# A change to a kernel

A Trainium2 kernel in raw Bass. Each change is traced through the code before it is run; then its result is given, and at the end why.

## The inputs

From the reference program:

~~~python
D_MODEL = 1024
BATCH = 1
SEQ = 128
DEPTH = 2
DEC_BATCH = 1
DEC_SEQ = 256
PAST_LEN = 128
GRID_W = 64
C_CONV = 256
CONV_W = 31
C_FNO = 256
FNO_GROUPS = 4
FNO_GW = C_FNO // FNO_GROUPS
N_HEADS = 8
HEAD_DIM = 64
C_RWKV = N_HEADS * HEAD_DIM
G_RANK = 128
W_RANK = 64
A_RANK = 64
N_DIR = 2
N_BRANCH = 3
D_FF = 2816
N_EXPERTS = 8
TOP_K = 2
D_FF_E = 1408
N_DENSE = (DEPTH + 1) // 2
N_MOE = DEPTH // 2
RMS_EPS = 1e-6
LN_EPS = 1e-5
GN_EPS = 64e-5
OFF_CONV = 0
OFF_FNO = OFF_CONV + 2 * C_CONV
OFF_RWKV = OFF_FNO + C_FNO
N_SHIFT = 3 * C_RWKV + G_RANK + N_DIR * (W_RANK + A_RANK)
OFF_GATE = OFF_RWKV + N_SHIFT
D_IN = OFF_GATE + N_BRANCH * D_MODEL
kernel_name = "hybrid_conv_fnet_rwkv7_diffusion_step"
~~~

The reference program's inputs, by name, type and shape:

~~~text
x_prompt: float32 [1, 128, 1024]
x_sample: float32 [1, 256, 1024]
state_rwkv: float32 [1, 2, 2, 8, 64, 64]
c: float32 [1, 1024]
c_ctx: float32 [1024]
norm1: float32 [2, 1024]
norm2: float32 [2, 1024]
w_ada: float32 [2, 1024, 6144]
b_ada: float32 [2, 6144]
w_in: float32 [2, 1024, 5760]
dw_w: float32 [2, 31, 256]
dw_b: float32 [2, 256]
conv_ln_g: float32 [2, 256]
conv_ln_b: float32 [2, 256]
w_conv_out: float32 [2, 256, 1024]
w_fno_out: float32 [2, 256, 1024]
shift_mu: float32 [2, 1920]
g_up: float32 [2, 128, 512]
dec_w0: float32 [2, 2, 512]
dec_up: float32 [2, 2, 64, 512]
iclr_a0: float32 [2, 2, 512]
iclr_up: float32 [2, 2, 64, 512]
k_k: float32 [2, 512]
k_a: float32 [2, 512]
r_k: float32 [2, 8, 64]
gn_g: float32 [2, 512]
gn_b: float32 [2, 512]
w_rwkv_out: float32 [2, 512, 1024]
w_o: float32 [2, 1024, 1024]
ffn_w_gate: float32 [1, 1024, 2816]
ffn_w_up: float32 [1, 1024, 2816]
ffn_w_down: float32 [1, 2816, 1024]
w_router: float32 [1, 1024, 8]
b_router: float32 [1, 8]
moe_w_gate: float32 [1, 8, 1024, 1408]
moe_w_up: float32 [1, 8, 1024, 1408]
moe_w_down: float32 [1, 8, 1408, 1024]
final_norm: float32 [1024]
~~~

## The kernel

This version passes the check below. Parts that the changes do not touch are left out, as marked.

~~~python
from contextlib import ExitStack
import numpy as np
import concourse.bass as bass
from concourse import mybir
P = 128
DM, DEPTH = 1024, 2
TP, TS = 128, 256
T = TP + TS
SEG = ((0, TP), (TP, T))
KD = DM // P
GRID, CONV_W = 64, 31
CC, CF, CR = 256, 256, 512
# ... lines 13 to 24 left out
NE, DE, KE = 8, 1408, 11
# ... lines 26 to 30 left out
E_PIECES += [("moe_w_down", k, 1, 0, DM) for k in range(KE - 1)]
E_PIECES += [("moe_w_down", KE - 1, 1, h * DM // 2, DM // 2) for h in range(2)]
# ... lines 33 to 35 left out
assert NPC % E_RAW == 0 and NPC % E_PARTS == 0
# ... lines 37 to 88 left out
    at, n = {}, 0
    for k, v in tables().items():
        at[k] = (n, v.shape[1])
# ... lines 92 to 137 left out
def build(nc, dram, outs, marks):
    yp, ys, new_state = outs
    tcol, ncols = table_columns()
    with ExitStack() as ctx:
# ... lines 142 to 146 left out
        def cut(name, start, n):
            used[name] = (start, start + n)
            assert start + n <= TOTAL, (name, start + n)
            return nc.alloc_sbuf_tensor_at(name, [P, n], F32, offset=base + 4 * start, align_bytes=4)[:, :]
# ... lines 151 to 164 left out
        pc = cut("pc", o, 24).rearrange("p (m c) -> p m c", m=NM); o += 24
        stat = cut("stat", o, 96); o += 96
        hT = cut("hT", o, KD * T).rearrange("p (k t) -> p k t", k=KD); o += KD * T
        low_end = o
        second = cut("second", o, ncols - n_first); o += ncols - n_first
        RING, SLOT = 6, 4 * 256
        ring = [cut(f"ring{i}", o + i * SLOT, SLOT) for i in range(RING)]; o += RING * SLOT
        low = cut("low", o, 3 * CR).rearrange("p (w c) -> p w c", w=3); o += 3 * CR
        z = cut("z", o, NZ * T).rearrange("p (m t) -> p m t", m=NZ)
        rows = cut("rows", o, 4 * P).rearrange("p (g c) -> p g c", g=4)
        crow = cut("crow", o + 4 * P, P)
        o += NZ * T
        cvT = cut("cvT", o, 2 * T).rearrange("p (m t) -> p m t", m=2); o += 2 * T
        fnT = cut("fnT", o, 2 * T).rearrange("p (m t) -> p m t", m=2); o += 2 * T
        kk = cut("kk", o, NM * T).rearrange("p (m t) -> p m t", m=NM); o += NM * T
        ffn_at = o
        AR = cut("AR", o, 2 * NM * T).rearrange("p (m c k t) -> p m c k t", m=NM, c=NC_, k=2)
        o += 2 * NM * T
        BK = cut("BK", o, 2 * NM * T).rearrange("p (k m t) -> p k m t", k=2, m=NM)
        Tt = cut("Tt", o, 24 * C).rearrange("p (c h w) -> p c h w", c=NCP, h=NH)
        inv = cut("inv", o + 24 * C, 24 * C).rearrange("p (c h w) -> p c h w", c=NCP, h=NH)
        U = cut("U", o + 24 * C, 24 * C).rearrange("p (c h w) -> p c h w", c=NCP, h=NH)
        yT = cut("yT", o, NM * T).rearrange("p (m t) -> p m t", m=NM)
        o += 2 * NM * T
        S1 = cut("S1", o, 24 * 256).rearrange("p (c h w) -> p c h w", c=NCP, h=NH)
        tmp4 = [cut(f"tmp{i}", o + i * NM * T, NM * T) for i in range(4)]
        ksq = cut("ksq", o + 3 * NM * T, NM * T).rearrange("p (m t) -> p m t", m=NM)
        adas = cut("adas", o + NM * T, NM * T)
        o += 24 * 256
        tok = cut("tok", o, 2 * NCP * CR).rearrange("p (k c w) -> p k c w", k=2, c=NCP)
        dec1, cum1 = cut("dec1", o, NM * T), cut("cum1", o + NM * T, NM * T)
        agn1 = cut("agn1", used["BK"][0], NM * T)
        fno_u = cut("fno_u", o, 2 * T).rearrange("p (m t) -> p m t", m=2)
        fno_z = cut("fno_z", o + 2 * T, NCP * 512).rearrange("p (j m w) -> p j m w", j=NCP, m=2)
        sq = cut("sq", o, KD * T).rearrange("p (k t) -> p k t", k=KD)
        xin = cut("xin", o, 3 * DM).rearrange("p (j d) -> p j d", j=3)
        o += 2 * NCP * CR
        shifted = cut("shifted", o - 2 * T, NM * T).rearrange("p (m t) -> p m t", m=NM)
        gain = cut("gain", o + 2 * T, NM * T)
        vtok = cut("vtok", o, NCP * CR).rearrange("p (c w) -> p c w", c=NCP)
        cq = cut("cq", o, 2 * T).rearrange("p (m t) -> p m t", m=2); o += NCP * CR
        conv_b = cut("conv_b", o + 2 * T, 2 * T).rearrange("p (m t) -> p m t", m=2)
        Y = cut("Y", o, NCP * CR).rearrange("p (c w) -> p c w", c=NCP); o += NCP * CR
        St = cut("St", o, NC_ * 512).rearrange("p (c m v) -> p c m v", c=NC_, m=NM)
        o += NC_ * 512
        Sfin = cut("Sfin", o, 256).rearrange("p (m v) -> p m v", m=NM); o += 256
        XW = o
        Wb = [cut(f"Wb{i}", o + 512 * i, 512) for i in range(2)]
        Xs = [cut(f"Xs{i}", o + 512 * i, 512) for i in range(2)]
        ada_at = {(l, g): cut(f"ada{l}_{g}", o + 512 * (g - 1) if g else used["adas"][0], 512)
                  for l in range(DEPTH) for g in range(3)}
        rs = cut("rs", o, T); o += 1024
        st_in = cut("st_in", o, 512); o += 512
        sout = cut("sout", o, 512); o += 512
        PADW = GRID + 30
        glu = cut("glu", o, 2 * NC_ * PADW).rearrange("p (m r t) -> p m r t", m=2, r=NC_); o += 2 * NC_ * PADW
        fsig = [cut(f"fsig{i}", ffn_at + KF * T + i * T, T) for i in range(3)]
        fprod = [cut(f"fprod{i}", ffn_at + KF * T + (3 + i) * T, T) for i in range(3)]
        assert ffn_at + (KF + 6) * T <= used["tok"][0] and used["kk"][1] - used["z"][0] >= KF * T
        ROUTER = TOTAL - 64 - NE
        assert o <= ROUTER, o
        wrt = cut("wrt", ROUTER, 64).rearrange("p (k e) -> p k e", k=KD)
        brt = cut("brt", ROUTER + 64, 1)
        at_ = lambda name: used[name][0]
        merged = [cut(f"merged{k}", at_("Tt") + (4 + k) * T if k < 4 else at_("kk") + (k - 4) * T, T) for k in range(KD)]
        h_parts = {
            "z": parts("h1", T, KD, at_("AR"), at_("BK")),
            "gate": parts("hg", T, KD, at_("AR"), at_("tok")),
            "ffn": parts("h2", T, KD, at_("tok"), at_("vtok")),
            "merged": parts("merged", T, KD, at_("z"), at_("z") + KD * T),
            "prod": parts("prod", T, KF, at_("z"), ffn_at),
        }
        assert at_("z") + 2 * KD * T <= used["cvT"][1]
        assert used["fno_z"][1] <= at_("shifted") and used["shifted"][1] <= at_("gain") and used["gain"][1] <= at_("conv_b")
        NSLOT = 3
        w_parts = [parts(f"weights{i}", P, 4, at_("St") + 1024 * i, at_("St") + 1024 * i + 512) for i in range(NSLOT)]
        branch_parts = [parts("fnp", T, 2, at_("low"), used["cq"][1]), parts("cvp", T, 2, at_("hT"), at_("hT") + 2 * T),
                        parts("yp", T, NM, at_("hT") + 4 * T, at_("Y"))]
        ring_r = [parts(f"ring{i}", 2 * SLOT // 4, 2, at_(f"ring{i}"))[0].rearrange("p a b -> p (a b)") for i in range(RING)]
        wide = [parts(f"wide{i}", P, 4, at_("hT") + 512 * i)[0] for i in range(3)]
# ... lines 245 to 256 stand in the diff
        wsel = cut("wsel", o, 9).rearrange("p (j w) -> p j w", w=3); o += 9
        wslot = cut("wslot", o, 1); o += 1
        wnext = cut("wnext", o, 1); o += 1
        rows_at = cut("rows_at", o, 1).bitcast(I32); o += 1
        esig = cut("esig", o, 512); o += 512
        lgT = cut("lgT", used["esig"][0], T)
        rt = cut("rt", o, 900); o += 900
        rt_i = rt[:, 560:600].bitcast(I32)
        row_next, row_slot = rt[:, 600:601], rt[:, 601:602].bitcast(I32)
        chosen = cut("chosen", low_end, 6 * DM).rearrange("p (j k d) -> p j k d", j=3, k=2)
        yacc = cut("yacc", used["hT"][0], 3 * DM).rearrange("p (j d) -> p j d", j=3)
        xtok = cut("xtok", used["xT"][0], 3 * DM).rearrange("p (j d) -> p j d", j=3)
        fin_row = cut("fin_row", o, DM); o += DM
        assert o <= E_RAW_AT
        o = E_RAW_AT
        e_raw = [cut(f"e_raw{i}", o + i * DM, DM) for i in range(E_RAW)]; o += E_RAW * DM
        e_w = [[p[:, 0, :] for p in parts(f"e_w{i}", DM, 1, o + 2 * i * DM, o + (2 * i + 1) * DM)] for i in range(E_PARTS)]
        assert o + 2 * E_PARTS * DM <= ROUTER
        BELOW_NORM = min(n for n in range(E_RAW) if used[f"e_raw{n}"][1] > used["sq"][0])
        assert used["e_raw0"][0] >= used["z"][0] + 2 * KD * T
        def tab(name):
            a, n = tcol[name]
            return first[:, a:a + n] if name in FIRST else second[:, a - n_first:a - n_first + n]
        ident, ones, heads, before, iota = (tab(k) for k in ("ident", "ones", "heads", "before", "iota"))
        pair_mask = tab("pair_mask").rearrange("p (d w) -> p d w", d=2)
        level_mask = tab("level_mask").rearrange("p (l w) -> p l w", l=2 * LEVELS)
        time_p = tab("time_p").rearrange("p (j k n) -> p j k n", j=1, k=2)
        time_s = tab("time_s").rearrange("p (j k n) -> p j k n", j=2, k=2)
        eps = {v: tab("eps")[:, i:i + 1] for i, v in enumerate((1e-6, 1e-5, 64e-5))}
        vat = {}
        for l in range(DEPTH):
            for gi, g in enumerate("AB"):
                r = 0
                for name, n in VEC[g]:
                    vat[name, l] = (2 * l + gi, r)
                    r += n
        def v(name, l, i=0, n=1):
            g, r = vat[name, l]
            return vec[:, g, r + i:r + i + n]
        def gsig(i):
            return tmp4[3 if i % 8 >= 4 else 0][:, (i % 4) * T:(i % 4 + 1) * T]
        out_rows = nc.dram_tensor("out_rows", [2 * T + 1, DM], F32, kind="Internal").ap()
        h_rows = nc.dram_tensor("h_rows", [T, DM], F32, kind="Internal").ap()
        sems = {}
        class Sem:
            def __init__(self, name):
                self.h, self.n = ctx.enter_context(nc.semaphore(name)), 0
        def sem(name):
            if name not in sems:
                sems[name] = Sem(name)
            return sems[name]
        def at(name, *key):
            return sem(name).h, marks.get((name,) + key, 1)
        class Counts:
            def __init__(self, steps):
                self.steps = steps
            def up(self, name, *key, by=1):
                s = sem(name)
                s.n += by
                marks[(name,) + key] = s.n
                if by == 1:
                    self.last = (s.h, s.n)
                return s.h, by
            def step(self):
                return self.up(self.steps)
            def read(self, *job):
                name = f"bank_free{marks.get(('bank',) + job, 0)}"
                self.last = at(name, *job)
                return sem(name).h, 1
            def fill(self, *job):
                return self.up(f"bank_full{marks[('bank',) + job]}", *job)
            def latest(self):
                return self.last
        def bank(*job):
            return psum[marks.get(("bank",) + job, 0)]
        def filled(*job):
            return at(f"bank_full{marks.get(('bank',) + job, 0)}", *job)
        def drained(*job):
            return at(f"bank_free{marks.get(('bank',) + job, 0)}", *job)
        blocks = []
        def cols(w, c0, n, k0=0, k=4):
            return w.rearrange("(k p) n -> p k n", p=P)[:, k0:k0 + k, c0:c0 + n], k, n
        def add(key, src, last):
            blocks.append((key, src, last))
        def halves(key, w, c0, n, last):
            for half in range(2):
                add(key + (half,), cols(w, c0, n, 4 * half), last)
        def add_ada(l, chunks):
            for i in chunks:
                for half in range(2):
                    for j in range(2):
                        add(("ada", l, i, half, j), cols(dram["w_ada"][l], 512 * i + 256 * j, 256, 4 * half), ("ada", l, i, half))
        add_ada(0, range(4))
        for l in range(DEPTH):
# ... lines 351 to 357 left out
            for b in BRANCHES:
                w, k = (("w_conv_out", 2), ("w_fno_out", 2), ("w_rwkv_out", 4))[b]
                for i in range(4):
                    add(("bw", l, b, i, 0), cols(dram[w][l], 256 * i, 256, 0, k), ("br", l, b, 2 * i + 1))
                    halves(("gate", l, b, i), dram["w_in"][l], OFF_G + DM * b + 256 * i, 256, ("gate", l, b, 2 * i + 1))
            for i in range(4):
                halves(("wo", l, i), dram["w_o"][l], 256 * i, 256, ("o", l, 2 * i + 1))
            if l % 2 == 0:
# ... lines 366 to 368 left out
                for i in range(KF):
                    add(("fd", l, i), cols(dram["ffn_w_down"][l // 2], 0, DM, i, 1), ("fd", l, i))
# ... lines 371 to 419 left out
        def _(sp):
            S = Counts("sync_step")
            for n, (key, (src, k, w), last) in enumerate(blocks):
                if key == ("z", 0, 3, 0):
                    sp.dma_start(second, dram["tables"][:, n_first:ncols]).then_inc(*S.up("second_in", by=16))
                if key == ("z", 0, 5, 0):
                    sti = st_in.rearrange("p (h k) -> p h k", h=NH)
                    for d in range(2):
                        sp.dma_start(sti[64 * d:64 * d + 64, :, :], dram["state_rwkv"][0, 0, d].rearrange("h v k -> v h k"))\
                            .then_inc(*S.up("st_in", 0, by=16))
                    sp.dma_start(wrt, dram["w_router"][0].rearrange("(k p) e -> p k e", p=P)).then_inc(*S.up("router_in", by=16))
                    sp.dma_start(brt[0:NE, :], dram["b_router"].rearrange("o e -> e o")).then_inc(*S.up("router_in", by=16))
                if key[0] == "z" and key[2:] == (2, 0):
# ... lines 433 to 435 left out
                    for i, src_ in enumerate((dram["dec_up"][l].rearrange("d r c -> (d r) c"),
                                              dram["iclr_up"][l].rearrange("d r c -> (d r) c"), dram["g_up"][l])):
                        sp.dma_start(low[:, i, :], src_).then_inc(*S.up("low_in", l, by=16))
# ... lines 439 to 447 left out
                sp.dma_start(dst, src).then_inc(*S.up(f"block_in{n % RING}", *key, by=16))
# ... lines 449 to 471 left out
            sp.dma_start(chosen, out_rows[1:2 * T + 1, :].rearrange("(j p k) d -> p j k d", j=3, k=2)).then_inc(*S.up("chosen_in", by=16))
            sp.wait_ge(sem("out_stored").h, 16 * 7)
        @block.tensor
        def _(pe):
# ... lines 476 to 953 left out
            def turn_tokens(ks):
                for k in ks:
                    b = begin("htok", k, use=HTOK_BANK[k])
                    for i in range(4):
                        j, kk_ = divmod(4 * k + i, KD)
                        last = transpose(b[:, i * P:(i + 1) * P], hT[:, kk_, j * P:(j + 1) * P])
                    last.then_inc(*E.fill("htok", k))
# ... lines 961 to 1008 left out
            def gather(h, part):
                for j in range(3):
                    last = mm(psum[2 + h][:, :], sel[:, j, :], hT_parts[part][:, j, h * 512:(h + 1) * 512],
                              part + j == 0, part == 1 and j == 2)
                if part == 1:
                    last.then_inc(s("e_gather"), 1)
# ... lines 1015 to 1030 left out
            def scatter(n_):
                j, half = divmod(n_, 2)
# ... lines 1033 to 1044 left out
            for k in range(6):
                pe.wait_ge(*drained("htok", k))
# ... lines 1047 to 1093 left out
        def _(act):
            E = Counts("act_step")
            a = act.activation
            for i, name in enumerate(("c_ctx", "c")):
                act.dma_start(crow[8 * i:8 * i + 8, :], flat(dram[name]).rearrange("(r c) -> r c", c=P))\
                    .then_inc(*E.up("crow_in", by=16))
            act.dma_start(first, dram["tables"][:, 0:n_first]).then_inc(*E.up("first_in", by=16))
            for j in range(3):
                src = dram["x_prompt"][0] if j == 0 else dram["x_sample"][0][(j - 1) * P:j * P, :]
                act.dma_start(xin[:, j, :], src).then_inc(*E.up("x_in", by=16))
            def rows_in(l):
                for g in (2 * l, 2 * l + 1):
                    r = 0
                    for name, n in VEC["AB"[g % 2]]:
                        act.dma_start(rows[r:r + n, g, :], flat(dram[name][l]).rearrange("(r c) -> r c", c=P))\
                            .then_inc(*E.up(f"rows_in{l}", by=16))
                        r += n
            def load_state(l):
                sti = st_in.rearrange("p (h k) -> p h k", h=NH)
                for d in range(2):
                    act.dma_start(sti[64 * d:64 * d + 64, :, :], dram["state_rwkv"][0, l, d].rearrange("h v k -> v h k"))\
                        .then_inc(*E.up("st_in", l, by=16))
            def vectors(l):
                act.wait_ge(*filled("vec", l))
                for g in (2 * l, 2 * l + 1):
                    n = sum(r for _, r in VEC["AB"[g % 2]])
                    ins = a(vec[:, g, 0:n], bank("vec", l)[:, g * P:g * P + n], ACT.Copy)
# ... lines 1121 to 1127 left out
            for k in range(KD):
                act.wait_ge(*filled("xt", k))
                a(xT[:, k, :], bank("xt", k)[:, 0:T], ACT.Copy).then_inc(*E.read("xt", k))
            def ada_copies(l, groups):
                for g in groups:
                    act.wait_ge(*at("block_used", "ada", l, 4 * g + 3, 1))
                    a(ada_at[l, g], psum[4 + g][:, :], ACT.Copy).then_inc(*E.up("ada_copied", l, g))
# ... lines 1135 to 1150 left out
            def root(l, which):
                act.wait_ge(*filled("norm", l, which))
                a(rs[:, 0:3], bank("norm", l, which)[:, 0:3], ACT.Sqrt, bias=eps[1e-6], scale=1.0 / DM)\
                    .then_inc(*E.read("norm", l, which))
            def convert(n):
# ... lines 1156 to 1158 left out
                posted.add(n)
# ... lines 1160 to 1163 left out
                a(w_parts[n % NSLOT][0], raw, ACT.Copy).then_inc(*E.up("rounded_ready", *key))
# ... lines 1165 to 1176 left out
            def rounded(phase, l, g, src):
                a(h_parts[phase][0][:, 2 * g:2 * g + 2, :], src, ACT.Copy).then_inc(*E.up("x_rounded", phase, l, g))
            s = lambda name: sem(name).h
            def e_round(i, n0, n1):
                for n in range(n0, n1):
# ... lines 1182 to 1189 left out
                    a(e_w[n % E_PARTS][0][:, 0:kn * w], e_raw[n % E_RAW][:, 0:kn * w], ACT.Copy).then_inc(s("e_rounded"), 1)
# ... lines 1191 to 1206 left out
            for l in range(DEPTH):
# ... lines 1208 to 1276 left out
                for n, job in enumerate(tiles):
# ... lines 1278 to 1280 left out
                    if job[0] == "z":
                        ins = a(z[:, m, :], src, ACT.Copy)
                    elif m < 2:
                        ins = a(cvT[:, m, :], src, ACT.Copy)
                    elif m < 4:
                        ins = a(conv_b[:, m - 2, :], src, ACT.Sigmoid)
                    else:
                        ins = a(fno_u[:, m - 4, :], src, ACT.Copy)
# ... lines 1289 to 1291 left out
                for j in range(NCP):
                    act.wait_ge(*filled("fno1", l, j))
                    a(fno_z[:, j, :, :], bank("fno1", l, j)[:, :].rearrange("p (m w) -> p m w", m=2), ACT.Copy)\
                        .then_inc(*E.read("fno1", l, j))
                for m in range(2):
                    act.wait_ge(*filled("fno2", l, m))
                    a(fnT[:, m, :], bank("fno2", l, m)[:, 0:T], ACT.Copy).then_inc(*E.read("fno2", l, m))
                for d in range(2):
                    for cp in range(NCP):
                        for i in range(3 if d == 0 else 2):
                            act.wait_ge(*filled("tok", l, d, cp, i))
                            dst = tok[:, i, cp, :] if i < 2 else vtok[:, cp, :]
                            a(dst, bank("tok", l, d, cp, i)[:, :], ACT.Copy).then_inc(*E.read("tok", l, d, cp, i))
                    act.wait_ge(*filled("s0", l, d))
                    act.wait_ge(*at("St_zero", l))
                    for hh in range(2):
                        r = slice(64 * hh, 64 * hh + 64)
                        ins = a(St[r, starts(d)[1], :, r], bank("s0", l, d)[r, 0:256].rearrange("p (m v) -> p m v", m=NM), ACT.Copy)
                    ins.then_inc(*E.read("s0", l, d))
                    for lev in range(1, LEVELS + 1):
                        for u in range(NCP):
                            act.wait_ge(*filled("X", l, d, lev, u))
                            n = 3 * lev + u
                            if n >= 5:
                                act.wait_ge(*filled("D", l, d, *divmod(n - 2, 3)))
                            a(Xs[n % 2], bank("X", l, d, lev, u)[:, :], ACT.Copy).then_inc(*E.read("X", l, d, lev, u))
# ... lines 1318 to 1320 left out
                    for i, step in enumerate(steps(d)):
# ... lines 1322 to 1325 left out
                        a(Wb[i % 2][q, :], bank("W", l, d, i)[q, :], ACT.Copy).then_inc(*E.read("W", l, d, i))
# ... lines 1327 to 1329 left out
                    if d == 0:
                        low_sigmoids(1, 0, range(2, NM))
                        low_sigmoids(1, 1, range(NM))
                        for cp in range(NCP):
# ... lines 1334 to 1336 left out
                            a(Y[:, cp, :], bank("Y", l, d, cp)[:, :], ACT.Copy).then_inc(*E.read("Y", l, d, cp))
# ... lines 1338 to 1342 left out
                    a(so, bank("sf", l, d)[0:64, :], ACT.Copy).then_inc(*E.read("sf", l, d))
                    act.wait_ge(*E.latest())
                    act.dma_start(new_state[0, l, d].rearrange("h v k -> v h k"), so.rearrange("p (h k) -> p h k", h=NH))\
                        .then_inc(*E.up("out_stored", "state", l, d, by=16))
                def branch_rounded(pos, src, g=0):
                    a(branch_parts[pos][0][:, 2 * g:2 * g + 2, :], src, ACT.Copy).then_inc(*E.up("branch_rounded", l, pos, g))
                def branch_convert(pos, m):
# ... lines 1350 to 1354 left out
                    a(high, raw, ACT.Copy).then_inc(*E.up("branch_high", l, pos, m))
# ... lines 1356 to 1362 left out
                for i in range(3 * KD):
# ... lines 1364 to 1369 left out
                    after_ = divmod(i + 1, KD)
# ... lines 1371 to 1384 left out
                        ada_copies(l, (1, 2))
                        act.wait_ge(*at("Y_centred", l))
                        a(tmp4[2].rearrange("p (c w) -> p c w", c=NCP), Y, ACT.Square).then_inc(*E.up("Ysq_ready", l))
                    if i == 3:
                        act.wait_ge(*at("Yvar_ready", l))
                        a(stat[:, 24:48], stat[:, 0:24], ACT.Sqrt, bias=eps[64e-5], scale=1.0 / HD)\
                            .then_inc(*E.up("Ystd_ready", l))
                        act.wait_ge(*filled("cln", l, 1))
                        a(cq[:, 0, :], bank("cln", l, 1)[:, 0:T], ACT.Sqrt, bias=eps[1e-5], scale=1.0 / CC)\
                            .then_inc(*E.read("cln", l, 1))
                    if i == KD - 1:
                        act.wait_ge(*at("cv_ready", l))
                        branch_rounded(1, cvT)
                    if i == 2 * KD - 1:
                        branch_convert(2, 0)
                    if i == 5:
                        act.wait_ge(*at("conv_affine", l))
                        a(cq, cvT, ACT.Sigmoid).then_inc(*E.up("conv_sig", l))
                    if b_ == 2 and m == 1 and l + 1 < DEPTH:
                        for i in range(NM):
                            act.wait_ge(*drained("gup", l, i))
                        ada_copies(l + 1, (0,))
                    if b_ == 2 and m > 0:
                        act.wait_ge(*at("gated", l, 2, m - 1))
                        a(h_parts["merged"][0][:, m - 1, :], merged[m - 1], ACT.Copy).then_inc(*E.up("m_rounded", l, m - 1))
                act.wait_ge(*at("gated", l, 2, KD - 1))
                a(h_parts["merged"][0][:, KD - 1, :], merged[KD - 1], ACT.Copy).then_inc(*E.up("m_rounded", l, KD - 1))
                for m in range(KD):
                    ahead("o", l, m)
                    if m == 4:
                        root_table()
                    if m in (3, 5, 7):
                        i = (m - 3) // 2
                        act.wait_ge(*drained("o", l, 2 * i + 1))
                        square_pair(l, 1, i)
                for m in (6, 7):
                    act.wait_ge(*drained("o", l, m))
                    square_one(l, 1, m)
                if l % 2 == 0:
                    start_phase(("fg", l), ("fu", l), ("fd", l))
                if l == DEPTH - 1:
                    e_round(0, 0, 1)
                root(l, 1)
                if l == DEPTH - 1:
                    a(stat[:, 95:96], eps[1e-6], ACT.Sigmoid)
                    e_round(0, 1, 2)
                act.wait_ge(*at("modA_ready", l, 1))
                modulate(l, 1)
                if l % 2 == 0:
                    for m in range(KF + 1):
                        if m < KF:
                            ahead("fg", l, m)
                            act.wait_ge(*filled("fg", l, m))
                            if m >= 3:
                                act.wait_ge(*drained("fu", l, m - 3))
                            a(fsig[m % 3], bank("fg", l, m)[:, 0:T], ACT.Sigmoid).then_inc(*E.up("fsig_ready", l, m))
                            ahead("fu", l, m)
                        if m > 0:
                            act.wait_ge(*drained("fu", l, m - 1))
                            a(h_parts["prod"][0][:, m - 1, :], fprod[(m - 1) % 3], ACT.Copy)\
                                .then_inc(*E.up("prod_rounded", l, m - 1))
                    root_table()
                    for n in phase_pieces(("fd", l)):
                        convert(n)
            act.wait_ge(*drained("norm_row", DEPTH - 1, 1))
            act.wait_ge(*filled("xtok", 2, 1))
            for j in range(2):
                for half in range(2):
                    a(xtok[:, j, half * 512:(half + 1) * 512], bank("xtok", j, half)[:, :], ACT.Copy)\
                        .then_inc(*E.read("xtok", j, half))
            def round_tokens(ks):
                for k in ks:
                    act.wait_ge(*filled("htok", k))
                    flatk = hT_parts[0].rearrange("p j d -> p (j d)")[:, k * 512:(k + 1) * 512]
                    a(flatk, bank("htok", k)[:, :], ACT.Copy).then_inc(*E.up("htok_rounded", k))
            act.wait_ge(*at("out_stored", "state", DEPTH - 1, 1))
            e_round(0, 2, E_AHEAD)
            round_tokens(range(2))
            act.wait_ge(*at("chosen_ready"))
            for i in range(2):
# ... lines 1465 to 1470 stand in the diff
                    a(hgt0[:, h * 512:(h + 1) * 512], psum[2 + h][:, :], ACT.Copy).then_inc(s("e_hgt"), 1)
            def e_hG_round(i):
                for h in range(2):
                    act.wait_ge(s("e_hT_full"), i * 2 + h + 1)
                    a(hG[0][:, 4 * h:4 * h + 4, :], psum[h][:, :].rearrange("p (k s) -> p k s", k=4), ACT.Copy)\
                        .then_inc(s("e_hG_rounded"), 1)
            e_gathered()
            act.dma_start(fin_row, dram["final_norm"].rearrange("(o d) -> o d", o=1).broadcast_to([P, DM]))\
                .then_inc(*E.up("fin_row_in", by=16))
            e_hG_round(0)
            act.wait_ge(*at("jobs_ready"))
            more = act.value_load(rt_i[0:1, 34:35], min_val=NE - 1, max_val=NJOB - 1)
# ... lines 1483 to 1488 stand in the diff
                for c, (c0, n) in enumerate(CHUNKS):
                    e_round(i, done, CHUNK_PIECES * (c + 1) + E_PARTS - 1)
                    done = CHUNK_PIECES * (c + 1) + E_PARTS - 1
                    act.wait_ge(s("e_used"), i * NPC + E_PARTS + CHUNK_PIECES * (c + 1))
                    act.wait_ge(s("e_prod"), i * 3 + 3 + c)
                    a(esig[:, 0:n], psum[2 * (c % 2)][:, 0:n], ACT.Sigmoid).then_inc(s("e_sig"), 1)
                    if c == 1 and last:
                        act.wait_ge(s("e_selT_full"), 1)
                        a(selT, psum[4][:, 0:3 * P].rearrange("p (j s) -> p j s", j=3), ACT.Copy).then_inc(s("e_selT"), 1)
                    if c == 1:
                        act.wait_ge(s("e_rows_at"), i + 1)
                        a(wslot, wnext, ACT.Copy).then_inc(s("e_wslot"), 1)
                    if c > 0:
                        e_turn(c - 1)
                e_round(i, done, done + 4)
                e_turn(2)
                if not last:
                    e_round(i, done + 4, GATHERED_AT + E_PARTS)
                    e_hG_round(i + 1)
                    e_round(i, GATHERED_AT + E_PARTS, NPC + E_AHEAD)
                else:
                    e_round(i, done + 4, NPC)
                act.wait_ge(s("e_wslot"), i + 1)
                act.wait_ge(s("e_saved"), i + 1)
                act.wait_ge(s("e_used"), i * NPC + E_PARTS + NPC)
                for half in range(2):
                    a((ey[0] if last else ey_row)[:, half * 512:(half + 1) * 512], psum[4 + half][:, :], ACT.Copy, scale=wslot)\
                        .then_inc(s("e_eyr"), 1)
            with act.Fori(0, more) as i:
                job(i, False)
            job(more, True)
            root_table()
            for j in range(3):
                act.wait_ge(*at("y_sum", j))
                a(htok[:, j, :], yacc[:, j, :], ACT.Square, accum_out=stat[:, 84 + j:85 + j]).then_inc(*E.up("y_squared", j))
                act.wait_ge(*at("y_squared", j))
                a(stat[:, 88 + j:89 + j], stat[:, 84 + j:85 + j], ACT.Sqrt, bias=eps[1e-6], scale=1.0 / DM)\
                    .then_inc(*E.up("y_root", j))
            for j in range(3):
                act.wait_ge(*at("y_ready", j))
                dst = yp[0] if j == 0 else ys[0][(j - 1) * P:j * P, :]
                act.dma_start(dst, yacc[:, j, :]).then_inc(*E.up("out_stored", "y", j, by=16))
        @block.vector
        def _(dve):
            E = Counts("dve_step")
            tt, ts, stt = dve.tensor_tensor, dve.tensor_scalar, dve.scalar_tensor_tensor
            M, A, SUB = ALU.mult, ALU.add, ALU.subtract
            dve.memset(condp, 0.0).then_inc(*E.step())
            dve.wait_ge(*E.latest())
            dve.wait_ge(*at("cond_sig"))
            tt(condp[:, :, 0:2], cond, bank("cvec")[:, 0:16].rearrange("p (s k) -> p k s", s=2), M).then_inc(*E.read("cvec"))
            def scaled_x(l, which, g):
                row = bank("norm_row", l, which)[:, 0:T]
                tt(hT[:, 2 * g:2 * g + 2, :], xT[:, 2 * g:2 * g + 2, :],
                   row.rearrange("p (a t) -> p a t", a=1).broadcast_to([P, 2, T]), M)\
                    .then_inc(*(E.up("xn_ready", l, which, g) if g < 3 else E.read("norm_row", l, which)))
            def normed(l, which, meanwhile=None):
                dve.wait_ge(*drained("norm", l, which))
                dve.reciprocal(rs[:, 0:3], rs[:, 0:3]).then_inc(*E.up("rs_ready", l, which))
                dve.wait_ge(*filled("norm_row", l, which))
                if meanwhile:
                    for g in range(4):
                        scaled_x(l, which, g)
                    meanwhile()
                for g in range(4):
                    if not meanwhile:
                        scaled_x(l, which, g)
                    dve.wait_ge(*E.latest())
                    k = 2 * g + 1
                    for s_, (t0, t1) in enumerate(SEG):
                        ins = ts(hT[:, k, t0:t1], hT[:, k, t0:t1], modAs[:, l, which, k, s_:s_ + 1],
                                 mods[:, l, 24 * which + k, s_:s_ + 1], M, A)
                    ins.then_inc(*E.up("h_odd", l, which, g))
                    if meanwhile and g > 0:
                        rest("z", l, g - 1, hT[:, 2 * g - 2:2 * g, :])
                    elif g == 2 and (which == 0 or l % 2 == 0):
                        rest("ffn" if which else "z", l, 1, hT[:, 2:4, :])
            def residual(job, l, gate, which):
                for m in range(KD):
                    src = bank(*job(m)) if job(m)[0] != "fdown" else psum[m]
# ... lines 1569 to 1611 left out
            for l in range(DEPTH):
# ... lines 1613 to 1709 left out
                def taps(n):
                    for i in range(done_taps[0], min(done_taps[0] + n, 2 * CONV_W)):
                        j, m = divmod(i, 2)
# ... lines 1713 to 1965 left out
            def token_rests(ks):
                for k in ks:
                    dve.wait_ge(*at("htok_rounded", k))
                    hi, lo = (p_.rearrange("p j d -> p (j d)")[:, k * 512:(k + 1) * 512] for p_ in hT_parts)
                    tt(lo, bank("htok", k)[:, :], hi.bitcast(F32), SUB).then_inc(*E.read("htok", k))
# ... lines 1971 to 2044 left out
            def add_output(n_):
                j, half = divmod(n_, 2)
# ... lines 2047 to 2120 left out
                for half in range(2):
                    add_output(2 * j + half)
                for half in range(2):
                    y = yacc[:, j, half * 512:(half + 1) * 512]
                    dve.wait_ge(s("e_sc_done"), 2 * j + half + 1)
                    tt(y, y, psum[2 * (j > 0) + half][:, :], M).then_inc(*E.step())
                dve.wait_ge(*E.latest())
                tt(yacc[:, j, :], yacc[:, j, :], xtok[:, j, :], A).then_inc(*E.up("y_sum", j))
            def finished(j):
                dve.wait_ge(*at("y_root", j))
                dve.reciprocal(stat[:, 92 + j:93 + j], stat[:, 88 + j:89 + j]).then_inc(*E.step())
                dve.wait_ge(*E.latest())
                stt(yacc[:, j, :], yacc[:, j, :], stat[:, 92 + j:93 + j], fin_row, M, M).then_inc(*E.up("y_ready", j))
            scaled(0)
            scaled(1)
            finished(0)
            scaled(2)
            finished(1)
            finished(2)
        @block.gpsimd
        def _(pool):
            E = Counts("pool_step")
            def rests(*kinds, first=0, count=None):
                for n in phase_pieces(*kinds)[first:count]:
                    key, _, raw, _ = pieces[n]
                    pool.wait_ge(*at("rounded_ready", *key))
                    wr, wl = w_parts[n % NSLOT]
                    pool.tensor_tensor(wl, raw, wr.bitcast(F32), ALU.subtract).then_inc(*E.up("rest_ready", *key))
            def add_square(l, which, k, m):
                if m % 2:
                    pool.wait_ge(*at("sq_ready", l, which, k // 2))
                else:
                    pool.wait_ge(*E.latest())
                pool.tensor_tensor(sq[:, k, :], sq[:, k, :], sq[:, m, :], ALU.add).then_inc(*E.up("sq_added", l, which, k))
            def x_rests(phase, l):
                for g in (0, 2):
                    pool.wait_ge(*at("x_rounded", phase, l, g))
                    xr, xl = (p[:, 2 * g:2 * g + 2, :] for p in h_parts[phase])
                    pool.tensor_tensor(xl, hT[:, 2 * g:2 * g + 2, :], xr.bitcast(F32), ALU.subtract)\
                        .then_inc(*E.up("x_parts_pool", phase, l, g))
            pool.memset(stat[:, 94:95], 0.0).then_inc(*E.up("zeroed", "stat"))
            for l in range(DEPTH):
                for k, m in ((0, 1), (2, 3), (0, 2), (4, 5)):
                    add_square(l, 0, k, m)
                rests(("z", l), ("cf", l), count=NSLOT)
                if l > 0:
                    x_rests("z", l)
                rests(("z", l), ("cf", l), first=NSLOT)
                pool.wait_ge(*filled("cf", l, 5))
                pool.memset(St, 0.0).then_inc(*E.up("St_zero", l))
                for d in range(2):
                    pool.wait_ge(*filled("pair", l, d, NCP - 1, NH // 2 - 1))
                    for u in range(NCP):
                        pool.tensor_copy(Tt[:, u, :, :], tab("eye64").rearrange("p (a w) -> p a w", a=1).broadcast_to([P, NH, C]))\
                            .then_inc(*E.up("Tt_eye", l, d, u))
                def branch_low(pos, m):
                    pool.wait_ge(*at("branch_high", l, pos, m))
                    raw, high, low_ = branch_weights(l, pos, m)
                    pool.tensor_tensor(low_, raw, high.bitcast(F32), ALU.subtract).then_inc(*E.up("branch_rest", l, pos, m))
                rests(("gate", l), count=NSLOT)
                branch_low(0, 0)
                for i in range(3 * KD):
                    rests(("gate", l), first=max(2 * i + 2, NSLOT), count=2 * i + 4)
                    after_ = divmod(i + 1, KD)
                    if after_[0] < 3 and own_piece(*after_):
                        branch_low(*after_)
                rests(("o", l), count=10)
                add_square(l, 1, 0, 1)
                rests(("o", l), first=10, count=13)
                add_square(l, 1, 2, 3)
                rests(("o", l), first=13)
                add_square(l, 1, 0, 2)
                add_square(l, 1, 4, 5)
                add_square(l, 1, 0, 4)
                if l % 2 == 0:
                    rests(("fg", l), ("fu", l), ("fd", l), count=NSLOT)
                    x_rests("ffn", l)
                    rests(("fg", l), ("fu", l), ("fd", l), first=NSLOT)
            pool.wait_ge(*filled("o", DEPTH - 1, KD - 1))
            pool.memset(ey_row, 0.0).then_inc(*E.up("zeroed", "row"))
# ... lines 2201 to 2216 stand in the diff
            pool.wait_ge(*at("jobs_ready"))
            more = pool.value_load(rt_i[0:1, 34:35], min_val=NE - 1, max_val=NJOB - 1)
            with pool.Fori(0, more) as i:
                pool.wait_ge(s("e_rows_at"), i + 2)
                pool.wait_ge(s("e_hT_full"), i * 2 + 2)
                pool.sem_inc(s("e_rows_go"), 1)
                pool.indirect_dma_start(hgt, None, h_rows, bass.IndirectOffsetOnAxis(rows_at, 0))\
                    .then_inc(s("e_rows_in"), 16)
                pool.wait_ge(s("e_row_slot"), i + 1)
                pool.wait_ge(s("e_eyr"), i * 2 + 4)
                pool.sem_inc(s("e_rows_go"), 1)
                pool.indirect_dma_start(out_rows, bass.IndirectOffsetOnAxis(row_slot, 0), ey_row, None).then_inc(s("e_stored"), 16)
                pool.wait_ge(s("e_stored"), i * 16 + 16)
                pool.sem_inc(s("e_saved"), 1)
_INS = ["x_prompt", "x_sample", "state_rwkv", "c", "c_ctx", "norm1", "norm2", "w_ada", "b_ada", "w_in",
        "dw_w", "dw_b", "conv_ln_g", "conv_ln_b", "w_conv_out", "w_fno_out", "shift_mu", "g_up",
        "dec_w0", "dec_up", "iclr_a0", "iclr_up", "k_k", "k_a", "r_k", "gn_g", "gn_b", "w_rwkv_out", "w_o",
        "ffn_w_gate", "ffn_w_up", "ffn_w_down", "w_router", "b_router",
        "moe_w_gate", "moe_w_up", "moe_w_down", "final_norm"]
_OUTS = [(1, TP, DM), (1, TS, DM), (1, DEPTH, 2, NH, HD, HD)]
def kernel(**inputs):
    import concourse.bacc as bacc
    from concourse.bass_utils import run_bass_kernel_spmd as run
    arrays = {n: np.ascontiguousarray(inputs[n]) for n in _INS}
    arrays["tables"] = np.concatenate(list(tables().values()), 1)
    marks = {}
    for _ in range(2):
        nc = bacc.Bacc("TRN2", target_bir_lowering=False, num_devices=1)
        dram = {n: nc.dram_tensor(f"in_{n}", a.shape, F32, kind="ExternalInput").ap() for n, a in arrays.items()}
        outs = [nc.dram_tensor(f"out_{i}", s, F32, kind="ExternalOutput").ap() for i, s in enumerate(_OUTS)]
        build(nc, dram, outs, marks)
    r = run(nc, [{f"in_{n}": a for n, a in arrays.items()}], core_ids=[0])
    return tuple(r.results[0][f"out_{i}"] for i in range(len(_OUTS)))
~~~

## The check

Each version is built for the chip and then run in the instruction-level simulator with its race detector on. The run must end, and the outputs must be finite and agree with the reference within bounds. A version can fail by a data race, a semaphore race, a deadlock, NaN or inf, wrong values, a read of memory that it has not written, or a refusal by the build. The simulator fills memory that was never written with NaN and refuses most reads of bytes that still belong to an earlier tile.

## Change 1, to the kernel above

~~~diff
--- before.py
+++ after.py
@@ -245,12 +245,13 @@
         o = low_end
         htok = cut("htok", o, 3 * DM).rearrange("p (j d) -> p j d", j=3)
         hT_parts = parts("htoken", DM, 3, o, o + 3 * DM)
-        h_sums = cut("h_sums", o, 3 * DM).rearrange("p (j d) -> p j d", j=3)
         hgt = cut("hgt", o + 3 * DM, DM); o += 6 * DM
         hG = parts("hG", P, KD, o, o + DM); o += 2 * DM
         eprod = cut("eprod", o, DE); o += DE
         hgt0 = cut("hgt0", used["eprod"][0], DM)
         ey = [p_[:, 0, :] for p_ in parts("ey", DM, 1, o, o + DM)]
+        h_sums = cut("h_sums", o, 3 * DM).rearrange("p (j d) -> p j d", j=3)
+        assert 3 * DM <= 2 * DM + 2 * DE
         ey_row = cut("ey_row", o, DM); o += 2 * DM
         eprodT = parts("eprodT", P, KE, o, o + DE); o += 2 * DE
         sel, selT = parts("sel", P, 3, o, o + 3 * P); o += 6 * P
@@ -1465,6 +1466,11 @@
                 a(rt[:, R_P + 3 * i:R_P + 3 * i + 3], rt[:, R_D:R_D + 3], ACT.Sigmoid, scale=1.0 if i == 0 else -1.0)\
                     .then_inc(*E.up("weights_ready", i))
             round_tokens(range(2, 6))
+            act.wait_ge(*at("rows_stored", "clear"))
+            for k in range(6):
+                act.wait_ge(*drained("htok", k))
+                j, half = divmod(k, 2)
+                a(h_sums[:, j, half * 512:(half + 1) * 512], bank("htok", k)[:, :], ACT.Copy).then_inc(*E.up("row_copied", k))
             def e_gathered():
                 for h in range(2):
                     act.wait_ge(s("e_gather"), h + 1)
@@ -1483,6 +1489,7 @@
             def job(i, last):
                 def e_turn(c):
                     act.wait_ge(s("e_pT_full"), i * 3 + c + 1)
+                    act.wait_ge(*at("rows_stored"))
                     src, dst, _ = e_turned(psum, eprodT, c)
                     a(dst, src, ACT.Copy).then_inc(s("e_pT"), 1)
                 done = E_AHEAD
@@ -2201,16 +2208,11 @@
             pool.wait_ge(*at("zeroed", "row"))
             for n in range(2 * T // P):
                 pool.dma_start(out_rows[n * P:(n + 1) * P, :], ey_row).then_inc(*E.up("rows_stored", by=16))
-            pool.dma_start(out_rows[2 * T:2 * T + 1, :], ey_row[0:1, :]).then_inc(*E.up("rows_stored", by=16))
+            pool.dma_start(out_rows[2 * T:2 * T + 1, :], ey_row[0:1, :]).then_inc(*E.up("rows_stored", "clear", by=16))
             e_rest(pool, lambda name: sem(name).h, e_raw, e_w, 0, 0)
-            for k in range(6):
-                pool.wait_ge(*drained("htok", k))
             s = lambda name: sem(name).h
-            pool.wait_ge(s("e_gather"), 2)
             for j in range(3):
-                pool.tensor_tensor(h_sums[:, j, :], hT_parts[0][:, j, :].bitcast(F32), hT_parts[1][:, j, :].bitcast(F32), ALU.add)\
-                    .then_inc(*E.up("row_summed"))
-                pool.wait_ge(*at("row_summed"))
+                pool.wait_ge(*at("row_copied", 2 * j + 1))
                 pool.dma_start(h_rows[j * P:(j + 1) * P, :], h_sums[:, j, :]).then_inc(*E.up("rows_stored", by=16))
             pool.wait_ge(*at("rows_stored"))
             pool.sem_inc(s("e_saved"), 1)
~~~

### Trace

1. The diff, hunk by hunk.
- Layout: `h_sums` (3·DM columns) moves from `low_end`, where it shared `hT_parts[0]`, to the start of `ey`, with a new assert.
- ACT, after `round_tokens(range(2, 6))`: a wait on `rows_stored`/"clear", then six waits on `drained("htok", k)`, six PSUM copies into `h_sums`, each raising `row_copied`.
- ACT `e_turn`: a new wait on the final `rows_stored`.
- Pool: the seventh clearing DMA gets the key "clear". The six `drained` waits, the `e_gather` wait and the three adds go. Each row DMA now waits for `row_copied` 2j+1.

2. Layout, in columns from `low_end`. The parts of `htok` take 0..3071 and 3072..6143, and `hgt` is 3072..4095. `hG` is 6144..8191 and `eprod` 8192..9599. `ey` is 9600..11647 and `ey_row` 9600..10623. `eprodT` is 11648..14463, its high part 11648..13055 and its low part 13056..14463. The new `h_sums` is 9600..12671. Row block 0 lies on `ey_row` and `ey[0]`, block 1 on `ey[1]`, and block 2 on the first 1024 columns of the high part of `eprodT`. The assert is 3072 <= 4864. `o` does not advance for `h_sums`, so no total changes.

3. Is `ey_row` still being read by the clearing DMAs when ACT writes block 0? `for n in range(2 * T // P)` gives six DMAs and the seventh has "clear": 7·16 = 112. ACT waits for 112 before the first copy. Row DMA j=0, the next to raise `rows_stored`, waits for `row_copied` of k=1, which follows that wait. No later increment can fill the 112, and 112 is the full count of all seven. The Trainium skill's DMA page says that only the full count shows completion, and this wait has it. Both the overlap and the count close.

4. Were older tenants of 9600..12671 still live? Pool already cleared 9600..10623 after `filled("o", DEPTH - 1, KD - 1)`. The rest belongs to earlier-phase storage: `second`, the ring, `low`, or the z and merged area. The new writes come after ACT has rounded the tokens, which come from the normalised `hT` after the last `o` phase and its consumers. The raw expert area starts at `E_RAW_AT`, above `assert o <= E_RAW_AT`. No printed late reader of the older names appears.

5. Data path of `h_sums`. k = 0 gives j=0 half 0, k = 1 gives j=0 half 1, k = 5 gives j=2 half 1. `turn_tokens` puts blocks 4k..4k+3 into bank k's 512 columns; flat k·512 is exactly j, half. Before, the rows were high + low; now they are the fp32 PSUM value the parts came from, equal within rounding. Source and destination are both [128, 512] fp32, and ScalarE may read PSUM and write SBUF. `row_copied` 2j+1 is 2, 4, 6. ACT raises the semaphore in its strict FIFO, so each value covers both halves.

6. The row DMAs read `h_sums` while later copies run: block 0 is read while blocks 1 and 2 are written, in disjoint columns. The final `rows_stored` is 7·16 + 3·16 = 160. ACT's block is built before Pool's, but `kernel` builds twice and `marks` carries 160 into the second build.

7. Who next writes those bytes?
- `eprodT` high: written in `e_turn`, which now waits for 160. In job 0, c=0, this stands before the copy. In later trips the monotonic value is already met.
- `ey_row`, or `ey[0]` in the last job: the ACT write waits `e_saved` >= i+1. The first `e_saved` increment is Pool's, after its wait for 160, so i=0 is safe. `ey[1]` is produced from the last job's row, later still.
- `eprodT` low starts at 13056, beyond 12671.

8. The removed `e_gather` wait guarded the in-place sum over `hT_parts[0]`, read by `gather` as moving operand. Pool no longer writes those parts. The first Pool-issued write into that area is `hgt` (3072..4095) in the loop, after `e_hT_full` >= 2. Those transposes need `hgt0`, which ACT copies after `e_gather` reaches 2. The low part is then out of use by `gather`. Pool's removed `drained` waits guarded its reads of the parts, and those reads are gone.

9. Can the waits cycle? ACT waits for 112, and Pool issues those DMAs with no dependence on `row_copied`. ACT waits for `drained("htok", 0..5)`, which DVE raises in `token_rests` after `htok_rounded`, and ACT has rounded all six already. Pool's `e_rest` precedes its `row_copied` wait; its rounded inputs come from `e_round(0, 0, 1)`, also before ACT's new lines. No printed edge returns from ACT's copies to their own cause.

10. Does ACT read a bank PE may already reuse? The copy reads `bank("htok", k)` after `drained`, raised by DVE's read. DVE is finished with that bank, so the ACT-DVE collision closes. On PE, `for k in range(6): pe.wait_ge(*drained("htok", k))` knows nothing of `row_copied`, and `gather` writes `psum[2 + h]`, banks 2 and 3. ACT's wait on `e_gather` comes after its copies and does not hold PE back. If `HTOK_BANK` contained 2 or 3, the gather could overwrite or collide with the copy; the PSUM page of the Trainium skill makes any such same-bank overlap an error. The values of `HTOK_BANK` are left out. Six banks are needed out of eight, so a map avoiding exactly 2 and 3 fits, and an explicit table in place of plain k points to some such avoidance.

11. Banks 0 and 1: their next printed use is `e_hT_full`, transposes of `hgt0`, which need `e_hgt`, raised after all six copies. Banks 0 to 3 of the gate and up products need `hG`, later again. Banks 4 and 5 of the down product come later too. Routing matmuls in the omitted PE lines cannot be placed.

12. Weighing. The SBUF overlaps close by 112, 160 and `e_saved`; the counts and waits run through. The riskiest new access is the second read of the `htok` banks after `drained`. For banks 0, 1, 4 and 5 it is closed by the `e_hgt` chain; for 2 and 3 it rests on the unprinted map. No printed line makes it fail, so the forecast is a pass, with a PSUM race as the main alternative.

Verdict before the run: it passes the check (chance of passing: 62 in 100).

### Result

The version passed the check. It also gave the right result on a Trainium2 chip.

## Why change 1 passed

A near version failed with a data race:

~~~text
RaceCondition: Single-core race (core 0)
READ(htoken_rounded_166) without proper synchronization with prior op WRITE(h_sums_168) which is Activation instruction #911, but this READ is only synchronized with Activation instructions through #910.
Prior Instruction I-15173 : ACT Activation wait:S[bank_free0]>=144 out=[dt.float32@h_sums_168_set:[[3072, 128], [1, 512]]] in=[dt.float32@bank0_set:[[512, 128], [1, 512]], 0, 1, 0] func=ActivationFunctionType.Copy  update:S[row_copied]++1
[cut]
~~~

From that version to this one:

~~~diff
--- before.py
+++ after.py
@@ -246,5 +246,4 @@
         htok = cut("htok", o, 3 * DM).rearrange("p (j d) -> p j d", j=3)
         hT_parts = parts("htoken", DM, 3, o, o + 3 * DM)
-        h_sums = cut("h_sums", o, 3 * DM).rearrange("p (j d) -> p j d", j=3)
         hgt = cut("hgt", o + 3 * DM, DM); o += 6 * DM
         hG = parts("hG", P, KD, o, o + DM); o += 2 * DM
@@ -252,4 +251,6 @@
         hgt0 = cut("hgt0", used["eprod"][0], DM)
         ey = [p_[:, 0, :] for p_ in parts("ey", DM, 1, o, o + DM)]
+        h_sums = cut("h_sums", o, 3 * DM).rearrange("p (j d) -> p j d", j=3)
+        assert 3 * DM <= 2 * DM + 2 * DE
         ey_row = cut("ey_row", o, DM); o += 2 * DM
         eprodT = parts("eprodT", P, KE, o, o + DE); o += 2 * DE
@@ -1466,4 +1467,5 @@
                     .then_inc(*E.up("weights_ready", i))
             round_tokens(range(2, 6))
+            act.wait_ge(*at("rows_stored", "clear"))
             for k in range(6):
                 act.wait_ge(*drained("htok", k))
@@ -1488,4 +1490,5 @@
                 def e_turn(c):
                     act.wait_ge(s("e_pT_full"), i * 3 + c + 1)
+                    act.wait_ge(*at("rows_stored"))
                     src, dst, _ = e_turned(psum, eprodT, c)
                     a(dst, src, ACT.Copy).then_inc(s("e_pT"), 1)
@@ -2206,5 +2209,5 @@
             for n in range(2 * T // P):
                 pool.dma_start(out_rows[n * P:(n + 1) * P, :], ey_row).then_inc(*E.up("rows_stored", by=16))
-            pool.dma_start(out_rows[2 * T:2 * T + 1, :], ey_row[0:1, :]).then_inc(*E.up("rows_stored", by=16))
+            pool.dma_start(out_rows[2 * T:2 * T + 1, :], ey_row[0:1, :]).then_inc(*E.up("rows_stored", "clear", by=16))
             e_rest(pool, lambda name: sem(name).h, e_raw, e_w, 0, 0)
             s = lambda name: sem(name).h
~~~

The easiest break is the storage of `h_sums`. The near version kept it at `low_end`, on `hT_parts[0]`. The old Pool add was held back by `pool.wait_ge(s("e_gather"), 2)`. The new ACT copies wait only for `drained("htok", k)`, while PE's `gather` still takes `hT_parts[part]` as its moving operand. ACT's copies pass on `drained`, and ACT's `e_gather` wait comes after the copies.

The message names this overlap: READ(`htoken_rounded_166`) against the ACT Copy I-15173 writing `h_sums_168` from bank0. The reader's engine is not printed; `gather` on PE is likely, since DVE's subtraction for that k has already raised `drained`.

Here `h_sums = cut("h_sums", o, 3 * DM)` stands after `ey`, at columns 9600 to 12671 from `low_end`, clear of the parts at 0 to 6143. The new neighbours are ordered by code. `act.wait_ge(*at("rows_stored", "clear"))` waits for 7·16 = 112 before `ey_row` is overwritten. `act.wait_ge(*at("rows_stored"))` waits for 160 before `eprodT` overwrites block 2. Pool raises its first `e_saved` only after 160, which protects block 0 from the first `e_eyr` copy.

The message states only that this read and this write are not ordered; that an overwrite needs an ordering edge after every earlier reader is the rule drawn from it.

The trace in hindsight. The forecast was right. Step 8 decided the point that the near version got wrong, with the layout of step 2: the removed `e_gather` wait protected `hT_parts[0]`, which the new copies no longer touch. Steps 3 and 7 close the new neighbours; 112, 160 and 9600 to 12671 recount correctly. Step 12 ranked the second read of the `htok` banks above this overlap. Step 10 rested on the unprinted `HTOK_BANK` and guessed that it avoids banks 2 and 3; the result settles that no conflict was found there, without showing the map. Step 4 on older tenants, step 7 on `ey[1]`, and step 9 on `e_rest` also leaned on left-out lines, and the pass supports them.

To carry over. When a copy moves to another engine and loses a wait, check whether its destination overlays an operand that the removed wait protected. If the destination moves, trace each new neighbour's last reader before it and next writer after it to a full-count wait.
